# A change to a kernel

A Trainium2 kernel in raw Bass. Each change is traced through the code before it is run; then its result is given, and at the end why.

## The inputs

From the reference program:

~~~python
D_MODEL = 1024
BATCH = 1
SEQ = 256
DEPTH = 2
GRID_W = 64
CTX_LEN = 256
EPS = 1e-6
GLA_HEADS = 4
GLA_DV = D_MODEL // 2 // GLA_HEADS
GLA_DK = GLA_DV // 2
GLA_RANK = 16
GLA_NORMALIZER = 16.0
GLA_CHUNK = 64
CONV_CH = D_MODEL // 2
CONV_WIDTH = 31
ATT_HEAD_DIM = 128
ATT_HEADS = D_MODEL // ATT_HEAD_DIM
ATT_KV_HEADS = max(1, ATT_HEADS // 4)
ATT_BLOCK = 128
ROPE_THETA = 10000.0
MOE_GROUPS = 4
MOE_EXPERTS_PER_GROUP = 4
MOE_EXPERTS = MOE_GROUPS * MOE_EXPERTS_PER_GROUP
MOE_TOP_K = 2
MOE_HIDDEN = D_MODEL // 2
N_EVEN = (DEPTH + 1) // 2
N_ODD = DEPTH // 2
EVEN_SPLITS = [GLA_HEADS * GLA_DK, GLA_HEADS * GLA_DK, GLA_HEADS * GLA_DV, GLA_HEADS * GLA_DV,
               GLA_RANK, GLA_RANK, CONV_CH, CONV_CH]
EVEN_IN = int(sum(EVEN_SPLITS))
EVEN_MIX = GLA_HEADS * GLA_DV + CONV_CH
ODD_IN = (ATT_HEADS + 2 * ATT_KV_HEADS) * ATT_HEAD_DIM
ODD_MIX = ATT_HEADS * ATT_HEAD_DIM
kernel_name = "hybrid_gla_conv_gqa_hmoe_dit"
~~~

The reference program's inputs, by name, type and shape:

~~~text
x: float32 [1, 256, 1024]
c: float32 [1, 1024]
ctx: float32 [1, 256, 1024]
c_ctx: float32 [1024]
ada_w: float32 [2, 1024, 6144]
ada_b: float32 [2, 6144]
even_w_in: float32 [1, 1024, 2592]
even_dec_w_f: float32 [1, 16, 256]
even_dec_b_f: float32 [1, 256]
even_dec_w_b: float32 [1, 16, 256]
even_dec_b_b: float32 [1, 256]
even_gla_norm_g: float32 [1, 128]
even_conv_w: float32 [1, 31, 1, 512]
even_conv_b: float32 [1, 512]
even_conv_norm_g: float32 [1, 512]
even_conv_norm_b: float32 [1, 512]
even_w_out: float32 [1, 1024, 1024]
odd_w_in: float32 [1, 1024, 1536]
odd_q_norm_g: float32 [1, 128]
odd_k_norm_g: float32 [1, 128]
odd_w_out: float32 [1, 1024, 1024]
moe_w_group: float32 [2, 1024, 4]
moe_b_group: float32 [2, 4]
moe_w_router: float32 [2, 1024, 4, 4]
moe_b_router: float32 [2, 4, 4]
moe_w_gate: float32 [2, 16, 1024, 512]
moe_w_up: float32 [2, 16, 1024, 512]
moe_w_down: float32 [2, 16, 512, 1024]
final_norm_g: float32 [1024]
~~~

## The kernel

This version passes the check below. Parts that the changes do not touch are left out, as marked.

~~~python
from contextlib import ExitStack
import numpy as np
import concourse.bass as bass
from concourse import mybir
ALU = mybir.AluOpType
ACT = mybir.ActivationFunctionType
F32 = mybir.dt.float32
I32 = mybir.dt.int32
U32 = mybir.dt.uint32
AX_X = mybir.AxisListType.X
P = 128
D = 1024
KC = D // P
NT = 4
NLAT = 2
# ... lines 16 to 23 left out
HEADS, KV, HD = 8, 2, 128
NEXP, EPG = 16, 4
# ... lines 26 to 33 stand in the diff
NO_TOKEN = 2 * NT * P
SLOTS = 6
# ... lines 36 to 42 stand in the diff
C_END = C_SUM + NEXP + EPG
A_Q, A_K, A_V, A_R, A_U, A_MIX = 0, 1024, 2048, 4096, 6144, 6144 + NPT * 2 * SEG
A_END = A_MIX + 4096
M_H2, M_XG, M_XT, M_HID, M_HT, M_Y, M_SM = 0, 2048, 4096, 6144, 7168, 8192, 10240
O_Q, O_KV, O_QT, O_KT, O_P, O_PT, O_O = 0, 2048, 4096, 6144, 7168, 8192, 10240
ADA_GROUPS = ((0, 0, 2, (1,)), (0, 2, 4, (4,)), (1, 0, 6, (1, 4)))
def constant_table():
    t = np.zeros((P, C_END), np.float32)
    r = np.arange(P)
    same = (r[:, None] // CHUNK) == (r[None, :] // CHUNK)
# ... lines 53 to 69 left out
    for j in range(NLAT):
        t[:, C_COS + 64 * j:C_COS + 64 * j + 64] = np.cos(ang[j * P:(j + 1) * P])
        t[:, C_SIN + 64 * j:C_SIN + 64 * j + 64] = np.sin(ang[j * P:(j + 1) * P])
# ... lines 73 to 82 stand in the diff
    out = [("g", l, 0), ("u", l, 0)]
    for e in range(1, NE[l]):
# ... lines 85 to 101 left out
    at = {b: k for k, b in enumerate(freed)}
# ... lines 103 to 115 left out
    after = range(len(freed), len(freed) + 3)
    order = sorted(at, key=at.get)
    return [slot[b] for b in order] + [k % SLOTS for k in after], [nth[b] for b in order], [need[b] for b in order]
def hybrid_dit(nc, A, out):
    stream, loads, front = weight_stream()
    SLOT, NTH, NEED = ring_places(stream, loads, front)
    at = {b: i for i, b in enumerate(stream)}
    ctx = ExitStack()
    with ctx:
        def sb(name, shape, dt=F32):
            return ctx.enter_context(nc.sbuf_tensor(name, shape, dt))
        sems = {}
        def sem(name):
            if name not in sems:
                sems[name] = ctx.enter_context(nc.semaphore(name))
            return sems[name]
# ... lines 132 to 135 left out
        cst = sb("cst", [P, C_END])
        modT = sb("modT", [P, KC * 24])
        cpar = sb("cpar", [P, NPT, 35])
# ... lines 139 to 145 stand in the diff
        x = xh[:, 0:4 * D].rearrange("p (j n) -> p j n", j=NT)
        hT = xh[:, 4 * D:8 * D].rearrange("p (c n) -> p c n", c=KC)
# ... lines 148 to 151 left out
        ident = cst[:, C_ID:C_ID + P]
        ones = cst[:, C_ONE:C_ONE + P]
        eps = cst[:, C_EPS:C_EPS + 1]
        modrow = mla[:, :].rearrange("r (b n) -> r b n", b=2)
        def view(o, *dims):
            n = int(np.prod(dims))
            v = ar[:, o:o + n]
            if len(dims) == 2:
                v = v.rearrange("p (a b) -> p a b", a=dims[0])
            if len(dims) == 3:
                v = v.rearrange("p (a b c) -> p a b c", a=dims[0], b=dims[1])
            return v
# ... lines 164 to 183 left out
        att_sum = k_t
        res = view(A_U, 2, 512)
# ... lines 186 to 192 stand in the diff
        ohT = view(O_O, HEADS, 256)
        rt = view(O_PT, 4, 512)
        moff = [M_SM]
        def small(n):
            o = moff[0]
            moff[0] += n
            assert moff[0] <= A_END
            return ar[:, o:o + n]
        w_rt, r_bias = ar[:, M_XG:M_XG + KC * 32], ar[:, M_XG + KC * 32:M_XG + KC * 32 + 20]
        lg = small(NT * 20)
# ... lines 203 to 214 stand in the diff
        key_rows, key_diag = view(M_H2, 8, P), view(M_H2 + 8 * P, 8, P)
        half = 2 * NLAT * NTL
        assert half + NTL + 9 <= 2 * NT * NTL
# ... lines 218 to 222 left out
        first_hot = view(M_HID, 2, NT * CAP[0])
        key_hit = yb[:, :, 512:1024]
        posy, posy_early = sm[:, 16:24].bitcast(I32), sm[:, 8:16].bitcast(I32)
# ... lines 226 to 234 stand in the diff
        def arrived(eng, i):
            eng.wait_ge(arrival(i), 16 * NTH[i])
        def flat(i):
            return ring[:, SLOT[i], :] if SLOT[i] < SLOTS else beside[SLOT[i] - SLOTS]
        def blk(i):
            return flat(i).rearrange("p (c n) -> p c n", c=KC)
# ... lines 241 to 246 left out
        LAST = NEXP
        ATT_BANK, KET_BANK, O_BANK = ((0, 1, 2, 3), (4, 5, 6, 7)), ((4, 5), (1, 3)), ((0, 2), (4, 6))
        KV_BANK = (((4, 5), (1, 3)), ((1, 3), (5, 7)))
# ... lines 250 to 257 left out
        def wait_proj(eng, u):
# ... lines 259 to 261 left out
            elif n == 3:
                eng.wait_ge(sem("block_used"), at["ein", 0, kind] + 1)
# ... lines 264 to 267 left out
        def wait_oproj(eng, u):
            if oproj_last(u):
                eng.wait_ge(sem("block_used"), at["oin", 0, {"kv": 2, "q0": 0, "q1": 1}[OUNITS[u][0]]] + 1)
            else:
                eng.wait_ge(sem("oproj"), sum(1 for v in range(u + 1) if not oproj_last(v)))
        def wait_res(eng, l, u):
            n = NT if l == 0 else NLAT
            h, j = u // n, u % n
            if j == n - 1:
                eng.wait_ge(sem("block_used"), at["eout" if l == 0 else "oout", 0, h] + 1)
            else:
                eng.wait_ge(sem("res_ps"), (0 if l == 0 else 2 * (NT - 1)) + (n - 1) * h + j + 1)
        def wait_expert(eng, kind, l, e):
            if isinstance(e, int):
# ... lines 282 to 285 left out
                eng.wait_ge(sem("block_used"), at[kind, l, e] + 1)
            else:
                eng.wait_ge(sem("block_used"), 3 * e + (at[kind, l, 2] - 5))
# ... lines 289 to 291 left out
        def xgt_copy(l, p, k):
# ... lines 293 to 295 left out
            return (xgT[:, p, 4 * k:4 * k + 4, 0:n],
                    ps[:, 3 + k, 0:4 * n].rearrange("p (c n) -> p c n", c=4))
        Y_BANK = 3
# ... lines 299 to 304 stand in the diff
            n = (512, 256)[k]
            return yb[:, p, 512 * k:512 * k + n], ps[:, 5 + k, 0:n]
        def store_y(tile, p, done):
            to = y_rows.rearrange("(t s) n -> t s n", s=CAP[0])[tile, :, :]
            nc.scalar.dma_start(to[:, 0:768], yb[0:CAP[0], p, 0:768]).then_inc(done, 16)
            nc.scalar.dma_start(to[:, 768:D].rearrange("(g q) n -> q g n", g=3),
                                yb[CAP[0]:P, p, 0:768].rearrange("q (g n) -> q g n", g=3)).then_inc(done, 16)
# ... lines 312 to 314 left out
        GATE_BANK = {(0, 2): (0, 2), (0, 5): (5, 7), (1, 2): (5, 6), (1, 5): (7, 1)}
# ... lines 316 to 345 left out
        def _(sp):
            def src(b):
# ... lines 348 to 364 left out
            def load(i, s, wide=None):
                if NEED[i]:
                    sp.wait_ge(sem("block_used"), NEED[i])
                sp.dma_start(blk(i) if wide is None else wide, s).then_inc(arrival(i), 16)
            sp.dma_start(c_cols[:, 0, :], A["c"].rearrange("a (p c) -> p (a c)", c=KC)).then_inc(sem("c_in"), 16)
            sp.dma_start(c_cols[:, 1, :], A["c_ctx"].rearrange("(p c) -> p c", c=KC)).then_inc(sem("c_in"), 16)
            sp.dma_start(cst[:, :], A["consts"]).then_inc(sem("consts_in"), 16)
            def moe_stream(l):
                def expert_load(kind, e, to=None):
                    to = e if to is None else to
# ... lines 375 to 377 left out
                if l == 1:
                    sp.wait_ge(sem("block_used"), at["oin", 0, 1] + 1)
# ... lines 380 to 392 left out
                with sp.Fori(0, NEXP // 2 - 3) as t:
                    for kind, e in turn if l == 0 else turn[1:] + [("d", 5)]:
                        i = at[kind, l, e]
                        sp.wait_ge(sem("block_used"), NEED[i] + SLOTS * t)
# ... lines 397 to 410 left out
            def overflow_stream(l):
# ... lines 412 to 415 left out
                with sp.If(n > first):
                    with sp.Fori(first, n) as t:
                        e = sp.value_load(ov_e[:, bass.ds(t, 1)], min_val=0, max_val=NEXP - 1)
                        for k, kind in enumerate("gud"):
                            sp.wait_ge(sem("block_used"), i0 + k - SLOTS + 1)
                            sp.dma_start(flat(i0 + k), expert_src(kind, l, e))\
                              .then_inc(sem(f"ov_weights{l}"), 16)
                        sp.wait_ge(sem(f"ov_step{l}"), OV_STEPS[l] * (t - first) + OV_D)
                        sp.sem_inc(sem("waits_passed"), 1)
            for b in loads[:front]:
                load(at[b], src(b))
            for b in stream[front:at[("g", 0, 0)]]:
# ... lines 428 to 434 stand in the diff
                    sp.wait_ge(sem(f"yg_in{NT - 1}"), 32)
                load(at[b], src(b))
            moe_stream(1)
            overflow_stream(1)
            sp.wait_ge(sem("out_stored"), 16 * NLAT)
        @block.tensor
        def _(pe):
            def mm(o, l, r, start=True, stop=True):
                return nc.tensor.matmul(o, l, r, start=start, stop=stop)
            def ada_block(g, n):
# ... lines 445 to 456 left out
                m.then_inc(sem("block_used"), 1)
# ... lines 458 to 579 left out
                m.then_inc(sem("block_used" if n == 3 else "proj"), 1)
# ... lines 581 to 709 left out
                        m.then_inc(sem("block_used" if j == n_tiles - 1 else "res_ps"), 1)
                        if h == 1:
                            beside_out(l, j)
            def even_out():
# ... lines 714 to 717 left out
                for c in (4, 5, 6, 7, 0, 1, 2, 3):
# ... lines 719 to 722 left out
                    for j in range(NT):
                        m = nc.tensor.matmul(ps[:, j, :], mix[:, c, j * P:(j + 1) * P], blk(i)[:, c, :], start=(c == 4),
                                             stop=(c == 3), skip_group_check=True)
                        if c == 3:
                            m.then_inc(sem("block_used" if j == NT - 1 else "res_ps"), 1)
# ... lines 728 to 731 left out
                for j in range(NT):
# ... lines 733 to 735 left out
                    m.then_inc(sem("block_used" if j == NT - 1 else "res_ps"), 1)
                    beside_out(0, j)
            def rows_and_router(l):
# ... lines 739 to 758 left out
                if l == 1:
                    pe.wait_ge(sem("x_added"), 2 * NT + 2 * NLAT)
# ... lines 761 to 784 left out
                if l == 1:
                    pe.wait_ge(sem("h2_act"), NT + NLAT)
# ... lines 787 to 804 left out
            def do_product(l, p, up, w):
                bank = 1 if up else 0
                for c in range(KC):
                    if l == 0:
                        for g in range(3):
                            m = mm(ps[32 * g:32 * g + 32, bank, 0:3 * P], xgT[:, p, c, 32 * g:32 * g + 32],
                                   w[:, c, 0:3 * P], c == 0, c == KC - 1)
                        for g in range(3):
                            m = nc.tensor.matmul(ps[96:128, bank, g * P:(g + 1) * P], xgT[:, p, c, 32 * g:32 * g + 32],
                                                 w[:, c, 3 * P:HID], start=c == 0 and g == 0,
                                                 stop=c == KC - 1 and g == 2, skip_group_check=True)
                        continue
                    wv = w[:, c, :].rearrange("p (i k) -> p i k", k=4)
                    for g in range(2):
# ... lines 819 to 824 stand in the diff
                        return hidT[:, p, c, 32 * g:32 * g + 32]
                    for c in range(HC):
                        for g in range(3):
                            mm(ps[32 * g:32 * g + 32, 5, :], tokens(g, c), w[:, c, 0:512], c == 0, c == HC - 1)
                        for g in range(2):
                            nc.tensor.matmul(ps[96:128, 5, 256 * g:256 * g + 256], tokens(g, c), w[:, c, 768:D],
                                             start=c == 0 and g == 0, stop=c == HC - 1 and g == 1,
                                             skip_group_check=True)
                    for c in range(HC):
                        for g in range(3):
                            mm(ps[32 * g:32 * g + 32, 6, 0:256], tokens(g, c), w[:, c, 512:768], c == 0, c == HC - 1)
                        m = mm(ps[96:128, 6, 0:256], tokens(2, c), w[:, c, 768:D], c == 0, c == HC - 1)
                    return m
                for c in range(HC):
                    for h in range(2):
                        m = mm(ps[64 * h:64 * h + 64, Y_BANK, :], hidT[:, p, c % 2, 64 * (c // 2):64 * (c // 2) + 64],
                               w[:, c, h * 512:(h + 1) * 512], c == 0, c == HC - 1)
                return m
# ... lines 843 to 855 left out
            def gate_up(l, e, p, i, t, up):
                pe.wait_ge(arrival(i), 16 * NTH[i] + 16 * t)
                if not up:
                    if isinstance(e, int) and e == 0:
                        pe.wait_ge(sem("xgT_act"), l + 1)
                    if l == 0 or not (isinstance(e, int) and e == 0):
# ... lines 862 to 868 stand in the diff
                if not (isinstance(e, int) and e == 0):
                    if l == 0:
# ... lines 871 to 877 stand in the diff
                        m = nc.tensor.matmul(acc(j, h), mixw[64 * h:64 * h + 64, p, j * P:(j + 1) * P],
                                             yb[64 * h:64 * h + 64, p, 0:512], start=False, stop=True, skip_group_check=True)
                return m
            def mix_in(e, p):
                pe.wait_ge(sem("y_dve"), EB[1] + e + 1)
                do_mix(p).then_inc(sem("mixed"), 1)
            def key_spread():
                pe.wait_ge(sem("mix_src"), 2)
                pe.wait_ge(sem("hid_ready"), EB[1] + 1)
                mm(ps[:, 1, :], ones, key_diag[:, 0:4, :].rearrange("p a b -> p (a b)"))
                mm(ps[:, 3, :], ones, key_diag[:, 4:8, :].rearrange("p a b -> p (a b)")).then_inc(sem("mix_src_ps"), 1)
# ... lines 889 to 910 stand in the diff
                    first_xt()
# ... lines 912 to 919 left out
                    key_spread()
# ... lines 921 to 927 stand in the diff
                    down(l, e - 1, 1 - p, i + 2, t)
# ... lines 929 to 949 left out
            def overflow(l, n):
# ... lines 951 to 957 stand in the diff
                        pe.wait_ge(sem("y_act"), NEXP)
                        pe.wait_ge(sem("y_dve"), NEXP)
                    with pe.Fori(first, n) as k:
                        t = k - first
                        pe.wait_ge(sem(f"ov_step{l}"), OV_STEPS[l] * t + OV_XGT)
                        pe.wait_ge(sem(f"ov_weights{l}"), 48 * t + 48)
                        do_product(l, b, False, blk(i0))
                        do_product(l, b, True, blk(i0 + 1)).then_inc(sem(f"ov_step{l}"), 1)
                        pe.wait_ge(sem(f"ov_step{l}"), OV_STEPS[l] * t + OV_HIDT)
                        wd = flat(i0 + 2).rearrange("p (c n) -> p c n", c=HC)
                        do_down(l, b, wd).then_inc(sem(f"ov_step{l}"), 1)
# ... lines 969 to 982 left out
            def odd_mixer():
# ... lines 984 to 986 left out
                for u, (kind, j) in enumerate(OUNITS):
# ... lines 988 to 997 left out
                    m.then_inc(sem("block_used" if oproj_last(u) else "oproj"), 1)
# ... lines 999 to 1013 left out
                pe.wait_ge(sem("qkT_taken"), KV + NLAT)
                pe.wait_ge(sem("oproj_taken"), len(OUNITS))
                def score(u):
# ... lines 1017 to 1019 left out
                    mm(ps[:, u % 3, :], qhT[:, h, j * P:(j + 1) * P], khT[:, h // 4, :]).then_inc(sem("score_ps"), 1)
# ... lines 1021 to 1073 left out
        def _(act):
            chain = [0]
            def link(ins):
                chain[0] += 1
                ins.then_inc(sem("act_chain"), 1)
                act.wait_ge(sem("act_chain"), chain[0])
            A_ = nc.scalar.activation
            def gates(l, sections=(2, 5)):
                for s in sections:
                    for r in ((0, 1) if l == 0 else (0,)):
                        for h in range(2):
                            act.wait_ge(sem("gate_rows"), gate_unit(l, s, r, h) + 1)
                            to, bank = gb[:, gate_slot(l, s, r), h * 512:(h + 1) * 512], GATE_BANK[l, s][h]
# ... lines 1087 to 1089 left out
                            else:
                                A_(to, ps[:, bank, :], ACT.Copy).then_inc(sem("gate_taken"), 1)
            def mod_taken(g, bank):
                act.wait_ge(sem("mod_cols"), g + 1)
                o, w = MOD_AT[ADA_GROUPS[g][0], (0, 1, 0)[g]][:2]
                A_(modT[:, o:o + KC * w], ps[:, bank, 0:KC * w], ACT.Copy).then_inc(sem("mod_taken"), 1)
# ... lines 1096 to 1099 left out
            def first_norm():
# ... lines 1101 to 1107 left out
                A_(rstd[:, 0:NT], ss[:, 8:8 + NT], ACT.Sqrt).then_inc(sem("root_done"), 1)
# ... lines 1109 to 1124 left out
            def row_root(k, j):
# ... lines 1126 to 1130 left out
                A_(rstd[:, j:j + 1], ss[:, 8 + j:9 + j], ACT.Sqrt).then_inc(sem("root_done"), 1)
# ... lines 1132 to 1157 left out
            def first_xgt(l):
                act.wait_ge(sem("xgT_ps"), l + 1)
                wait_expert(act, "u", l, -2)
                A_(*xgt_copy(l, 0, 0), ACT.Copy).then_inc(sem("xgT_act"), 1)
            def silu(l, e, p):
# ... lines 1163 to 1175 stand in the diff
            def last_taken():
# ... lines 1177 to 1185 stand in the diff
                if l == 0:
                    last_taken()
# ... lines 1188 to 1196 left out
                n = act.value_load(ov_n, min_val=0, max_val=MAXOV)
                step(NEXP - 1, 1)
# ... lines 1199 to 1209 stand in the diff
                    with act.Fori(first, n) as k:
                        t = k - first
                        act.wait_ge(sem(f"ov_step{l}"), OV_STEPS[l] * t + OV_GU)
                        A_(hid[:, b, 0:hid_width(l)], ps[:, 0, 0:hid_width(l)], ACT.Silu).then_inc(sem(f"ov_step{l}"), 1)
# ... lines 1214 to 1249 left out
            def decays(pt):
                for d in range(2):
# ... lines 1252 to 1254 left out
                    A_(lastS[:, 2 * pt + d, :], end, ACT.Copy).then_inc(sem("last_ready"), 1)
# ... lines 1256 to 1269 left out
            def outputs_taken(pt):
                for hh in range(2):
                    h = 2 * pt + hh
                    act.wait_ge(sem("o_sum"), h + 1)
                    A_(mix[:, h, :], ps[:, O_BANK[pt][hh], :], ACT.Copy).then_inc(sem("o_copied"), 1)
# ... lines 1275 to 1328 left out
            def odd_mixer():
# ... lines 1330 to 1338 left out
                for u, (kind, j) in enumerate(OUNITS):
# ... lines 1340 to 1357 left out
                    elif kind != "kv" and j == NLAT - 1:
                        half = int(kind[1])
# ... lines 1360 to 1386 left out
            def query_columns(h4, j):
                act.wait_ge(sem("qkT_ps"), KV + 2 * h4 + j + 1)
                A_(qhT[:, 4 * h4:4 * h4 + 4, j * P:(j + 1) * P],
                   ps[:, 7 if h4 else 6 + j, :].rearrange("p (a b) -> p a b", a=4), ACT.Copy).then_inc(sem("qkT_taken"), 1)
# ... lines 1391 to 1397 left out
            def head_out(h):
                act.wait_ge(sem("oh_ps"), h + 1)
                A_(ohT[:, h, :], ps[:, 5 + h % 2, 0:256], ACT.Copy).then_inc(sem("oh_taken"), 1)
            for j in range(NT):
                src = A["x"] if j < NLAT else A["ctx"]
                act.dma_start(x[:, j, :], src[0, (j % 2) * P:(j % 2 + 1) * P, :]).then_inc(sem(f"x_in{j}"), 16)
            act.wait_ge(sem("c_in"), 32)
            act.wait_ge(sem("silu_zero"), 1)
            A_(silu_c[:, :, 10:12], c_cols[:, :, :].rearrange("p r c -> p c r"), ACT.Silu).then_inc(sem("silu_ready"), 1)
# ... lines 1407 to 1417 left out
            for j in range(NLAT):
                act.wait_ge(sem("sq_done"), SQBASE[3] + NLAT + j)
# ... lines 1420 to 1422 left out
                A_(rstd[:, j:j + 1], ss[:, 8 + j:9 + j], ACT.Sqrt).then_inc(sem("root_done"), 1)
# ... lines 1424 to 1427 left out
        def _(dve):
            chain = [0]
            def link(ins):
                chain[0] += 1
                ins.then_inc(sem("dve_chain"), 1)
                dve.wait_ge(sem("dve_chain"), chain[0])
            V = nc.vector
            def ada_added(g):
# ... lines 1436 to 1438 left out
                for h in range(2):
                    dve.wait_ge(sem("block_used"), ada_last(g, h) + 1)
# ... lines 1441 to 1448 left out
            def first_norm():
                dve.wait_ge(sem("sq_done"), NT)
                mean_square(NT, D, MS[0])
                for j in range(NT):
                    V.tensor_scalar(xn0[:, j, :], x[:, j, :], rstd[:, j:j + 1], None, ALU.mult).then_inc(sem("xn0_ready"), 1)
# ... lines 1454 to 1472 left out
            def combined_norm():
                def weighted(j):
                    dve.wait_ge(sem("y_scaled"), j + 1)
# ... lines 1476 to 1482 stand in the diff
                    dve.wait_ge(sem("mix_taken"), j + 1)
                def gated(j):
                    slot = 2 + (0 if j < NLAT else 1)
# ... lines 1486 to 1516 left out
            def router(l):
# ... lines 1518 to 1561 left out
                def r12(name):
                    return R[name][:, 0:2 * n].rearrange("p (k j) -> p k j", k=2)
# ... lines 1564 to 1574 left out
                link(V.tensor_reduce(r12("ek"), r32("t12"), AX_X, ALU.add))
                V.tensor_scalar(r12("ne"), r12("ek"), -1.0, float(NEXP - 1), ALU.mult, ALU.add)
                link(V.tensor_tensor(r32("lower"), experts_row, r12("ek").unsqueeze(3).to_broadcast([P, 2, n, 16]), ALU.is_lt))
                dve.wait_ge(sem("ranks"), l + 1)
                cap = CAP[l]
# ... lines 1580 to 1586 left out
                for e in range(2 - l):
                    hot = pick if l == 1 else first_hot[:, e, :].rearrange("p (j n) -> p j n", j=NT)
# ... lines 1589 to 1595 left out
                V.tensor_reduce(r12("r12"), r32("t12"), AX_X, ALU.add)
# ... lines 1597 to 1603 left out
                link(V.tensor_tensor(ct, R["r12"][:, 0:2 * n].unsqueeze(2).to_broadcast([P, 2 * n, MAXOV]),
                                     thr.to_broadcast([P, 2 * n, MAXOV]), ALU.is_ge))
# ... lines 1606 to 1614 stand in the diff
                V.tensor_tensor(slot_hot[:, 0:2 * n, :], ps[:, 1, 384:512].unsqueeze(1).to_broadcast([P, 2 * n, P]),
                                R["sl"][:, 0:2 * n].unsqueeze(2).to_broadcast([P, 2 * n, P]), ALU.is_equal)
# ... lines 1617 to 1622 left out
                py = r12("py") if l == 0 else key_cols[:, 0:4].rearrange("p (k j) -> p k j", k=2)
# ... lines 1624 to 1632 left out
            def weights_and_overflow(l):
# ... lines 1634 to 1644 left out
                if l == 0:
                    py = R["py"].rearrange("p (k j) -> p k j", k=2)
# ... lines 1647 to 1650 left out
                    link(V.scalar_tensor_tensor(posy_early, not_now, 4096.0, R["py"], ALU.mult, ALU.add))
                    link(V.scalar_tensor_tensor(not_now, R["tile"], float(EARLY), last_w, ALU.is_lt, ALU.add))
                    V.scalar_tensor_tensor(now3[:, :, 0:2], not3[:, :, 0:2], 4096.0, py[:, :, 0:2], ALU.mult, ALU.add)
                    V.scalar_tensor_tensor(now3[:, :, 2:4], last3[:, :, 2:4], 4096.0, py[:, :, 2:4], ALU.mult, ALU.add)\
# ... lines 1655 to 1663 stand in the diff
                for d in (1, 2, 4, 8):
                    link(V.tensor_copy(b[:, 0:d], a[:, 0:d]))
                    link(V.tensor_tensor(b[:, d:16], a[:, d:16], a[:, 0:16 - d], ALU.add))
                    a, b = b, a
                link(V.tensor_copy(ov_n, a[0:1, 15:16]))
# ... lines 1669 to 1675 stand in the diff
                if l == 1:
                    link(V.tensor_copy(key_cols[:, 4:8].rearrange("p (k j) -> p k j", k=2),
                                       sm[:, 0:8].rearrange("p (k j) -> p k j", k=2)[:, :, 0:n]))
                    for b in range(2):
                        dve.wait_ge(sem(f"h2_stored{b}"), 8 * (NT + NLAT))
                    V.tensor_tensor(key_diag, ident.unsqueeze(1).to_broadcast([P, 8, P]),
                                    key_cols.unsqueeze(2).to_broadcast([P, 8, P]), ALU.mult).then_inc(sem("mix_src"), 1)
# ... lines 1683 to 1689 stand in the diff
                V.scalar_tensor_tensor(key_hit[:, p, :], key_rows[:, 0:4, :].rearrange("p a b -> p (a b)"), col,
# ... lines 1691 to 1694 left out
            def gated_y(p):
                return V.tensor_tensor(yb[:, p, 0:512], ps[:, Y_BANK, :], gb[:, 1, 0:512], ALU.mult)
# ... lines 1697 to 1708 stand in the diff
                    for r in range(3):
                        cols = hid[32 * r:32 * r + 32, p, 0:3 * P].rearrange("s (q i c) -> s q c i", q=3, c=HC)
                        for q in range(3):
                            V.transpose(hidT[32 * q:32 * q + 32, p, :, 32 * r:32 * r + 32], cols[:, q, :, :])
                    for g in range(3):
                        m = V.transpose(hidT[96:P, p, :, 32 * g:32 * g + 32],
                                        hid[96:P, p, g * P:(g + 1) * P].rearrange("s (i c) -> s c i", c=HC))
                    return m
                for r in range(4):
                    cols = hid[32 * r:32 * r + 32, p, 0:256].rearrange("s (q i c) -> s q c i", q=4, c=2)
                    for q in range(4):
                        m = V.transpose(hidT[32 * q:32 * q + 32, p, 0:2, 32 * r:32 * r + 32], cols[:, q, :, :])
                return m
# ... lines 1722 to 1745 stand in the diff
                    first_xgt()
# ... lines 1747 to 1750 left out
                if l == 1:
                    dve.wait_ge(sem("mix_src_ps"), 2)
# ... lines 1753 to 1759 stand in the diff
                    if not last:
                        rows_turned(l, e + 1, 1 - p)
# ... lines 1762 to 1782 left out
            def overflow(l, n):
                first, b = 1 - l, 1 - l
                with dve.If(n > first):
# ... lines 1786 to 1792 stand in the diff
                        dve.wait_ge(sem(f"ov_step{l}"), OV_STEPS[l] * t + OV_HID)
                        do_hidden_t(l, b).then_inc(sem(f"ov_step{l}"), 1)
                        dve.wait_ge(sem(f"ov_step{l}"), OV_STEPS[l] * t + OV_D)
                        if l == 0:
                            dve.wait_ge(sem("y_stored1"), 256)
# ... lines 1798 to 1804 stand in the diff
            def residual(l, n_tiles, base):
                for h in range(2):
# ... lines 1807 to 1872 left out
            def decayed(pt):
                for d in range(2):
                    for k, (dst, src) in enumerate(((q_t[pt], qT), (k_t[pt], kT))):
                        dve.wait_ge(sem("qk_exp"), 4 * pt + 2 * d + k + 1)
                        V.tensor_tensor(dst[:, d, :], dst[:, d, :], src[:, pt, :], ALU.mult).then_inc(sem("qk_ready"), 1)
# ... lines 1878 to 1900 left out
            def recurrence(pt):
                dve.wait_ge(sem("dec_ready"), 2 * pt + 2)
                for k in range(7):
                    for d in range(2):
# ... lines 1905 to 1907 left out
                        src = ps[:, KV_BANK[pt][d][n % 2], (n // 2) * P:(n // 2 + 1) * P]
# ... lines 1909 to 2043 left out
        def _(pool):
            chain = [0]
            def link(ins):
                chain[0] += 1
                ins.then_inc(sem("pool_chain"), 1)
                pool.wait_ge(sem("pool_chain"), chain[0])
# ... lines 2050 to 2083 left out
                    pool.wait_ge(sem("xgT_dve"), EB[l] + e - 1 - l)
# ... lines 2085 to 2102 left out
                    pool.wait_ge(sem("xgT_dve"), EB[l] + NEXP - l)
# ... lines 2104 to 2136 left out
                        pool.wait_ge(sem("block_used"), at["u" if j == 2 else "d", 0, LAST] + 1)
# ... lines 2138 to 2146 left out
            small = [(par_rows[0:31, :], A["even_conv_w"].rearrange("a w b n -> (a w b) n")),
# ... lines 2148 to 2169 left out
                    pool.wait_ge(sem("block_used"), at["u", 0, 2] + 1)
# ... lines 2171 to 2206 left out
~~~

## The check

Each version is built for the chip and then run in the instruction-level simulator with its race detector on. The run must end, and the outputs must be finite and agree with the reference within bounds. A version can fail by a data race, a semaphore race, a deadlock, NaN or inf, wrong values, a read of memory that it has not written, or a refusal by the build. The simulator fills memory that was never written with NaN and refuses most reads of bytes that still belong to an earlier tile. The race detector takes semaphore waits and drains, with what follows from them, as order. Queue order serves between TensorE's matmuls and transposes, except in the row-tile case below; on another engine it does not order a compute instruction's write after an earlier compute instruction's read, whatever the distance. It also counts as data races, when nothing orders them, two engines on one PSUM bank and 32-partition quadrant, reads included; two matmuls from different row tiles of one tiling mode into one bank and quadrant; and two Pool instructions in which different Q7 cores both read or both write the same 16 partitions, the cores being counted from each operand's start partition. A wait on an engine's compute instruction covers its earlier compute instructions. Most reads of SBUF or PSUM bytes last written under another tensor's name are refused, padding included.

## Change 1, to the kernel above

~~~diff
--- before.py
+++ after.py
@@ -26,8 +26,10 @@
 HID = 512
 HC = HID // P
 CAP = (96, 64)
-MAXOV = 10
-assert max((2 * n * P - 2) // cap for n, cap in zip((NT, NLAT), CAP)) == MAXOV
+NARROW = 32
+FULL = 2 * NT * P // (CAP[0] + NARROW + 1)
+MAXOV = 2 * FULL + (2 * NT * P - FULL * (CAP[0] + NARROW + 1) > CAP[0])
+assert MAXOV >= (2 * NLAT * P - 2) // CAP[1]
 NTL = NEXP + MAXOV + 1
 NE = (NEXP + 1, NEXP)
 EPS = 1e-6
@@ -36,7 +38,7 @@
 BW = KC * 512
 GRID_W = 64
 C_ID, C_LO, C_UP, C_ONE, C_TRI, C_COS, C_SIN = 0, 128, 256, 384, 512, 640, 768
-C_EPS, C_W4, C_E, C_OVI, C_TOK, C_SEL = 896, 897, 901, 917, 933, 937
+C_EPS, C_W4, C_E, C_TOK, C_SEL = 896, 897, 901, 917, 921
 C_ADD = C_SEL + 12
 C_THR = C_ADD + 3
 C_SUM = C_THR + 2 * MAXOV
@@ -73,10 +75,11 @@
     t[:, C_EPS] = EPS
     t[:, C_W4:C_W4 + 4] = [4, 3, 2, 1]
     t[:, C_E:C_E + NEXP] = np.arange(NEXP)
-    t[:, C_OVI:C_OVI + 16] = np.arange(16)
     t[:, C_TOK:C_TOK + NT] = r[:, None] + P * np.arange(NT)[None, :] - NO_TOKEN
     for l in range(2):
         t[:, C_THR + MAXOV * l:C_THR + MAXOV * (l + 1)] = CAP[l] * np.arange(1, MAXOV + 1)
+        if l == 0:
+            t[:, C_THR + 1:C_THR + MAXOV] -= CAP[0] - NARROW
     return t
 BESIDE = (("u", 0, 2), ("g", 1, 2), ("u", 1, 2))
 def moe_blocks(l):
@@ -139,7 +142,7 @@
         silu_c = sb("silu_c", [P, KC, 42])
         ss = sb("ss", [P, 16])
         rstd = sb("rstd", [P, 16])
-        sm = sb("sm", [P, 64])
+        sm = sb("sm", [P, 60])
         ps = ctx.enter_context(nc.psum_tensor("ps", [P, 8, 512], F32))
         h2_rows = nc.dram_tensor("h2_rows", (NT * P, D), F32, kind="Internal").ap()
         y_rows = nc.dram_tensor("y_rows", ((NEXP + MAXOV) * CAP[0], D), F32, kind="Internal").ap()
@@ -186,7 +189,7 @@
         h2s, xg, xgT = view(M_H2, 2, D), view(M_XG, 2, D), view(M_XT, 2, KC, P)
         hid, hidT, yb = view(M_HID, 2, HID), view(M_HT, 2, HC, P), view(M_Y, 2, D)
         yg = [hflat[:, 0:2048].rearrange("p (k n) -> p k n", k=2), modrow, view(M_XT, 2, D), view(M_HID, 2, D)]
-        last_mix = view(M_H2, 3, 512)
+        last_mix = view(M_H2, 512)
         q_tok, kv_tok = view(O_Q, 2, D), view(O_KV, NT, 512)
         qhT, khT = view(O_QT, HEADS, 256), view(O_KT, KV, 512)
         prob, probT = view(O_P, 2, 512), view(O_PT, 2, NT, 256)
@@ -203,12 +206,12 @@
         R = {k: small(NT * n) for k, n in dict(
             gm=1, ge=4, gx=4, gs=1, pg=1, eq=4, sc=4, mx=1, ohg=4, el=4, m1=1, oh1=4, e2=4, m2=1,
             oh2=4, dd=1, ex=1, dn=1, rd=1, M12=32, MM=20, t12=32, lower=32,
-            ek=2, r12=2, kk=2, ke=2, sl=2, ne=2, xk=2, tile=2, py=2, tmp=16).items()}
+            ek=2, r12=2, kk=2, ke=2, sl=2, ne=2, xk=2, tile=2, py=2, pb=2, tmp=16).items()}
         nov, inc, inc2 = (small(NEXP) for _ in range(3))
         cmp_c, cmp_t, ov_t = small(NEXP * MAXOV), small(2 * NT * MAXOV), small(17 * MAXOV)
         tile_hot = small(2 * NT * NTL)
         slot_hot = view(M_Y, 2 * NT, P)
-        last_hot = small(NT * CAP[0]).rearrange("p (j n) -> p j n", j=NT)
+        last_hot = small(NT * NARROW).rearrange("p (j n) -> p j n", j=NT)
         last_w, not_now = small(2 * NT), small(2 * NT)
         logitsT = view(M_Y + 2 * NT * P, 512)
         w1, w2 = sm[:, 0:4], sm[:, 4:8]
@@ -226,9 +229,9 @@
         EARLY = NEXP - 2
         idx = sm[:, 24:24 + NTL].bitcast(I32)
         idxc = sm[:, 24 + NTL:26 + NTL].bitcast(I32)
-        ov_n = sm[0:1, 53:54].bitcast(I32)
-        ov_e = sm[0:1, 54:54 + MAXOV].bitcast(I32)
-        assert 26 + NTL <= 53 and 54 + MAXOV <= 64
+        ov_n = sm[0:1, 26 + NTL:27 + NTL].bitcast(I32)
+        ov_e = small(MAXOV)[0:1, :].bitcast(I32)
+        assert 27 + NTL <= 60 and MAXOV <= NEXP
         block = ctx.enter_context(nc.Block())
         def arrival(i):
             return sem(f"block_in{min(SLOT[i], SLOTS)}")
@@ -299,6 +302,8 @@
         IDX_BANK = (0, 3)
         def acc(j, h):
             return ps[:, 4 + 2 * j + h, :]
+        def narrow(l, e):
+            return l == 0 and isinstance(e, int) and e == LAST
         def hid_width(l):
             return 3 * P if l == 0 else HID // 2
         def y_copy(p, k):
@@ -428,7 +433,7 @@
                 load(at[b], src(b))
             moe_stream(0)
             for b in stream[at[("d", 0, LAST)] + 1:at[("g", 1, 0)]]:
-                if b == ("oin", 0, 0):
+                if b == ("oin", 0, 2):
                     for p in range(2):
                         sp.wait_ge(sem(f"y_stored{p}"), 256)
                 if b == ("oout", 0, 0):
@@ -819,6 +824,18 @@
                         m = mm(ps[64 * g:64 * g + 64, bank, 0:256], xgT[:, p, c, 0:64],
                                wv[:, :, 2 * g:2 * g + 2], c == 0, c == KC - 1)
                 return m
+            def narrow_product(p, up, w):
+                for c in range(KC):
+                    for q in range(4):
+                        m = mm(ps[32 * q:32 * q + 32, int(up), 0:P], xgT[:, p, c, 0:NARROW],
+                               w[:, c, q * P:(q + 1) * P], c == 0, c == KC - 1)
+                return m
+            def narrow_down(p, w):
+                for c in range(HC):
+                    for q in range(4):
+                        m = mm(ps[32 * q:32 * q + 32, 5, 0:256], hidT[:, p, c, 0:NARROW],
+                               w[:, c, 256 * q:256 * q + 256], c == 0, c == HC - 1)
+                return m
             def do_down(l, p, w):
                 if l == 0:
                     def tokens(g, c):
@@ -862,7 +879,10 @@
                         pe.wait_ge(sem("xgT_dve"), EB[l] + e + 1 - l)
                 if not (isinstance(e, int) and e == 0 and l == 0):
                     pe.wait_ge(sem("hid_ready" if up else "silu_done"), EB[l] + e)
-                do_product(l, p, up, blk(i)).then_inc(sem("block_used"), 1)
+                if narrow(l, e):
+                    narrow_product(p, up, blk(i)).then_inc(sem("block_used"), 1)
+                else:
+                    do_product(l, p, up, blk(i)).then_inc(sem("block_used"), 1)
             def down(l, e, p, i, t):
                 pe.wait_ge(arrival(i), 16 * NTH[i] + 16 * t)
                 pe.wait_ge(sem("hidT_ready"), EB[l] + e + 1)
@@ -871,7 +891,10 @@
                         pe.wait_ge(sem("y_act"), e)
                     pe.wait_ge(sem("y_dve"), EB[l] + e)
                 wd = flat(i).rearrange("p (c n) -> p c n", c=HC)
-                do_down(l, p, wd).then_inc(sem("block_used"), 1)
+                if narrow(l, e):
+                    narrow_down(p, wd).then_inc(sem("block_used"), 1)
+                else:
+                    do_down(l, p, wd).then_inc(sem("block_used"), 1)
             def do_mix(p):
                 for j in range(NLAT):
                     for h in range(2):
@@ -889,22 +912,22 @@
             def last_turned():
                 pe.wait_ge(sem("mix_src"), 1)
                 for j in range(NT):
-                    nc.tensor.transpose(ps[0:96, 7, j * P:(j + 1) * P], last_hot[:, j, 0:96], ident)
-                    for g, b in enumerate((7, 5, 6)):
-                        m = mm(ps[96:P, b, j * P:(j + 1) * P], last_hot[:, j, 32 * g:32 * g + 32], ident)
+                    for q in range(4):
+                        m = mm(ps[32 * q:32 * q + 32, 7, j * P:(j + 1) * P], last_hot[:, j, :], ident)
                 m.then_inc(sem("mix_src_ps"), 1)
             def mix_rows(j):
                 if j == 0:
-                    pe.wait_ge(sem("y_act"), NE[0])
                     pe.wait_ge(sem("y_dve"), NE[0])
                 if j >= 2:
                     pe.wait_ge(sem("mix_taken"), j - 1)
                 b, cols = 4 + 2 * (j % 2), slice(j * P, (j + 1) * P)
-                mm(ps[:, b, :], last_mix[0:96, 0, cols], yb[0:96, 0, 0:512])
-                mm(ps[:, b + 1, 0:256], last_mix[0:96, 0, cols], yb[0:96, 0, 512:768])
-                for g in range(3):
-                    m = mm(ps[:, b + 1, 256:512], last_mix[96:P, g, cols], yb[96:P, 0, 256 * g:256 * g + 256], g == 0, g == 2)
-                m.then_inc(sem("mixed"), 1)
+                for half in range(2):
+                    if half:
+                        pe.wait_ge(sem("mixed"), 2 * j + 1)
+                    for q in (half, 2 + half):
+                        part = slice(32 * q, 32 * q + 32)
+                        m = mm(ps[:, b + q // 2, 256 * half:256 * half + 256], last_mix[part, cols], yb[part, 0, 0:256])
+                    m.then_inc(sem("mixed"), 1)
             def experts(l):
                 pe.wait_ge(sem("h2_act"), NT + NLAT if l else NT)
                 if l == 0:
@@ -921,7 +944,7 @@
                 def step(e, p, i, t):
                     gate_up(l, e, p, i, t, False)
                     if isinstance(e, int) and e == 1:
-                        pe.wait_ge(sem("mix_src_taken"), 4 + 2 * l)
+                        pe.wait_ge(sem("mix_src_taken"), 1 + 2 * l)
                     elif l == 1:
                         mix_in(e - 2, p)
                     gate_up(l, e, p, i + 1, t, True)
@@ -951,7 +974,7 @@
                 i0, b = OV_PLACE[l], 1 - l
                 first = 1 - l
                 if l == 1:
-                    pe.wait_ge(sem("mixed"), NT + NEXP)
+                    pe.wait_ge(sem("mixed"), 2 * NT + NEXP)
                 with pe.If(n > first):
                     if l == 0:
                         pe.wait_ge(sem("hid_ready"), NE[0])
@@ -1163,13 +1186,12 @@
                 wait_expert(act, "g", l, e)
                 if not (isinstance(e, int) and e < 2 and l == 0):
                     act.wait_ge(sem("hidT_ready"), EB[l] + e - 1)
-                A_(hid[:, p, 0:hid_width(l)], ps[:, 0, 0:hid_width(l)], ACT.Silu).then_inc(sem("silu_done"), 1)
+                hw = P if narrow(l, e) else hid_width(l)
+                A_(hid[:, p, 0:hw], ps[:, 0, 0:hw], ACT.Silu).then_inc(sem("silu_done"), 1)
             def y_half(e, p):
                 wait_expert(act, "d", 0, e)
                 y_free(act, e, p)
                 A_(*y_copy(p, 0), ACT.Copy).then_inc(sem("y_act"), 1)
-                if isinstance(e, int) and e == LAST:
-                    return
                 act.wait_ge(sem("y_act"), e + 1)
                 act.wait_ge(sem("y_dve"), e + 1)
                 store_y(e, p, sem(f"y_stored{p}"))
@@ -1177,9 +1199,7 @@
                 act.wait_ge(sem("mix_src_ps"), 1)
                 for b in range(2):
                     act.wait_ge(sem(f"h2_stored{b}"), 8 * NT)
-                A_(last_mix[0:96, 0, :], ps[0:96, 7, :], ACT.Copy).then_inc(sem("mix_src_taken"), 1)
-                for g, b in enumerate((7, 5, 6)):
-                    A_(last_mix[96:P, g, :], ps[96:P, b, :], ACT.Copy).then_inc(sem("mix_src_taken"), 1)
+                A_(last_mix, ps[:, 7, :], ACT.Copy).then_inc(sem("mix_src_taken"), 1)
             def experts(l):
                 first_xgt(l)
                 silu(l, 0, 0)
@@ -1199,11 +1219,7 @@
                 if l == 0:
                     step(LAST, 0)
                 overflow(l, n)
-                if l == 0:
-                    A_(rstd[:, 15:16], eps, ACT.Sqrt)
-                    y_half(LAST, 0)
-                else:
-                    A_(rstd[:, 15:16], eps, ACT.Sqrt)
+                A_(rstd[:, 15:16], eps, ACT.Sqrt)
             def overflow(l, n):
                 first, b = 1 - l, 1 - l
                 with act.If(n > first):
@@ -1476,7 +1492,7 @@
                     link(V.scalar_tensor_tensor(yg[j][:, 0, :], yg[j][:, 1, :], w2[:, j:j + 1], yg[j][:, 0, :],
                                                 ALU.mult, ALU.add))
                 def last_added(j):
-                    dve.wait_ge(sem("mixed"), j + 1)
+                    dve.wait_ge(sem("mixed"), 2 * j + 2)
                     b = 4 + 2 * (j % 2)
                     V.tensor_tensor(yg[j][:, 0, :], yg[j][:, 0, :], ps[:, b:b + 2, :].rearrange("p a b -> p (a b)"), ALU.add)\
                         .then_inc(sem("mix_taken"), 1)
@@ -1606,9 +1622,13 @@
                 V.tensor_reduce(r12("xk"), r32("t12"), AX_X, ALU.add)
                 link(V.tensor_reduce(R["kk"][:, 0:2 * n], ct, AX_X, ALU.add))
                 V.scalar_tensor_tensor(r12("sl"), r12("kk"), -float(cap), r12("r12"), ALU.mult, ALU.add)
+                if l == 0:
+                    V.tensor_scalar(r12("pb"), r12("kk"), 2.0, float(CAP[0] - NARROW), ALU.is_ge, ALU.mult)
                 V.tensor_tensor(r12("ke"), r12("kk"), r12("ek"), ALU.add)
                 link(V.tensor_tensor(r12("xk"), r12("xk"), r12("ne"), ALU.add))
                 link(V.scalar_tensor_tensor(r12("xk"), r12("kk"), 0.0, r12("xk"), ALU.is_gt, ALU.mult))
+                if l == 0:
+                    V.tensor_tensor(r12("sl"), r12("sl"), r12("pb"), ALU.add)
                 link(V.tensor_tensor(r12("tile"), r12("xk"), r12("ke"), ALU.add))
                 th = tile_hot[:, 0:2 * n * NTL].rearrange("p (t k) -> p t k", t=2 * n)
                 th4 = tile_hot[:, 0:2 * n * NTL].rearrange("p (k j t) -> p k j t", k=2, t=NTL)
@@ -1655,9 +1675,9 @@
                         .then_inc(sem("positions"), 1)
                     dve.wait_ge(sem("positions"), 1)
                     link(V.tensor_tensor(last_w, last_w, sm[:, 0:2 * NT], ALU.mult))
-                    hot = slot_hot[:, :, 0:CAP[0]]
-                    link(V.tensor_tensor(hot, hot, last_w.unsqueeze(2).to_broadcast([P, 2 * NT, CAP[0]]), ALU.mult))
-                    V.tensor_tensor(last_hot, slot_hot[:, 0:NT, 0:CAP[0]], slot_hot[:, NT:2 * NT, 0:CAP[0]], ALU.add)\
+                    hot = slot_hot[:, :, 0:NARROW]
+                    link(V.tensor_tensor(hot, hot, last_w.unsqueeze(2).to_broadcast([P, 2 * NT, NARROW]), ALU.mult))
+                    V.tensor_tensor(last_hot, slot_hot[:, 0:NT, 0:NARROW], slot_hot[:, NT:2 * NT, 0:NARROW], ALU.add)\
                         .then_inc(sem("mix_src"), 1)
                 a, b = inc, inc2
                 link(V.tensor_copy(a, nov))
@@ -1669,7 +1689,7 @@
                 tv = ov_t[0:1, 0:16 * MAXOV].rearrange("p (i k) -> p i k", k=16)
                 te = ov_t[0:1, 16 * MAXOV:17 * MAXOV]
                 link(V.tensor_tensor(tv, a[0:1, :].unsqueeze(1).to_broadcast([1, MAXOV, 16]),
-                                     cst[0:1, C_OVI:C_OVI + MAXOV].unsqueeze(2).to_broadcast([1, MAXOV, 16]), ALU.is_le))
+                                     cst[0:1, C_E:C_E + MAXOV].unsqueeze(2).to_broadcast([1, MAXOV, 16]), ALU.is_le))
                 link(V.tensor_reduce(te, tv, AX_X, ALU.add))
                 link(V.tensor_scalar(te, te, float(NEXP - 1), None, ALU.min))
                 V.tensor_copy(ov_e, te).then_inc(sem("routed"), 1)
@@ -1683,7 +1703,7 @@
             def mix_weights(e, p):
                 first = isinstance(e, int) and e < 2
                 if not first:
-                    dve.wait_ge(sem("mixed"), NT + e - 1)
+                    dve.wait_ge(sem("mixed"), 2 * NT + e - 1)
                 do_mix_weights(e, p)
             def do_mix_weights(e, p):
                 col = slot_col[:, e:e + 1] if isinstance(e, int) else slot_col[:, bass.ds(e, 1)]
@@ -1697,12 +1717,17 @@
             def first_xgt():
                 dve.wait_ge(sem("xgT_ps"), 1)
                 V.tensor_copy(*xgt_copy(0, 0, 1)).then_inc(sem("xgT_dve"), 1)
-            def do_rows_turned(l, p):
-                for g in range(CAP[l] // 32):
+            def do_rows_turned(l, p, n):
+                for g in range(n // 32):
                     slots = slice(32 * g, 32 * g + 32)
                     for q in range(4):
                         m = V.transpose(xgT[32 * q:32 * q + 32, p, :, slots],
                                         xg[slots, p, :].rearrange("s (c q i) -> s q c i", c=KC, q=4)[:, q, :, :])
+                return m
+            def narrow_hidden_t(p):
+                for q in range(4):
+                    part = slice(32 * q, 32 * q + 32)
+                    m = V.transpose(hidT[part, p, :, 0:NARROW], hid[part, p, 0:P].rearrange("s (i c) -> s c i", c=HC))
                 return m
             def do_hidden_t(l, p):
                 if l == 0:
@@ -1722,24 +1747,28 @@
             def rows_turned(l, e, p):
                 dve.wait_ge(sem(f"xg_in{p}"), 16 * (XGB[l][p] + 1 - l * (1 - p)) + 8 * (e - p))
                 wait_expert(dve, "u", l, e - 2)
-                do_rows_turned(l, p).then_inc(sem("xgT_dve"), 1)
+                do_rows_turned(l, p, NARROW if narrow(l, e) else CAP[l]).then_inc(sem("xgT_dve"), 1)
             def hidden(l, e, p):
                 dve.wait_ge(sem("silu_done"), EB[l] + e + 1)
                 wait_expert(dve, "u", l, e)
-                hw = hid_width(l)
+                hw = P if narrow(l, e) else hid_width(l)
                 V.tensor_tensor(hid[:, p, 0:hw], hid[:, p, 0:hw], ps[:, 1, 0:hw], ALU.mult).then_inc(sem("hid_ready"), 1)
             def hidden_t(l, e, p):
                 dve.wait_ge(sem("hid_ready"), EB[l] + e + 1)
                 wait_expert(dve, "d", l, e - 2)
-                do_hidden_t(l, p).then_inc(sem("hidT_ready"), 1)
+                if narrow(l, e):
+                    narrow_hidden_t(p).then_inc(sem("hidT_ready"), 1)
+                else:
+                    do_hidden_t(l, p).then_inc(sem("hidT_ready"), 1)
             def y_half(l, e, p):
                 wait_expert(dve, "d", l, e)
                 if l == 0:
                     y_free(dve, e, p)
-                    V.tensor_copy(*y_copy(p, 1)).then_inc(sem("y_dve"), 1)
+                    to, src = (yb[:, p, 0:256], ps[:, 5, 0:256]) if narrow(l, e) else y_copy(p, 1)
+                    V.tensor_copy(to, src).then_inc(sem("y_dve"), 1)
                 else:
                     if not (isinstance(e, int) and e < 2):
-                        dve.wait_ge(sem("mixed"), NT + e - 1)
+                        dve.wait_ge(sem("mixed"), 2 * NT + e - 1)
                     gated_y(p).then_inc(sem("y_dve"), 1)
             def experts(l):
                 if l == 0:
@@ -1753,7 +1782,7 @@
                     for k, b in enumerate((1, 3)):
                         V.tensor_copy(key_rows[:, 4 * k:4 * k + 4, :].rearrange("p a n -> p (a n)"), ps[:, b, :])\
                             .then_inc(sem("mix_src_taken"), 1)
-                    dve.wait_ge(sem("mix_src_taken"), 6)
+                    dve.wait_ge(sem("mix_src_taken"), 3)
                 def step(e, p, last=False):
                     if l == 1:
                         mix_weights(e - 1, 1 - p)
@@ -1786,7 +1815,7 @@
                     with dve.Fori(first, n) as k:
                         t = k - first
                         dve.wait_ge(sem(f"ov_xg{l}"), 16 * t + 16)
-                        do_rows_turned(l, b).then_inc(sem(f"ov_step{l}"), 1)
+                        do_rows_turned(l, b, CAP[l]).then_inc(sem(f"ov_step{l}"), 1)
                         dve.wait_ge(sem(f"ov_step{l}"), OV_STEPS[l] * t + OV_SILU)
                         hw = hid_width(l)
                         V.tensor_tensor(hid[:, b, 0:hw], hid[:, b, 0:hw], ps[:, 1, 0:hw], ALU.mult).then_inc(sem(f"ov_step{l}"), 1)
@@ -1798,7 +1827,7 @@
                             V.tensor_copy(*y_copy(1, 0))
                             V.tensor_copy(*y_copy(1, 1)).then_inc(sem("ov_step0"), 1)
                         else:
-                            dve.wait_ge(sem("mixed"), NT + NEXP)
+                            dve.wait_ge(sem("mixed"), 2 * NT + NEXP)
                             do_mix_weights(k + NEXP, 0)
                             gated_y(0).then_inc(sem("ov_step1"), 1)
                             dve.wait_ge(sem("ov_step1"), OV_MIX * t + OV_MIX)
~~~

### Trace

1. Hunks in order.
 - Constants: `NARROW`, `FULL`, a new `MAXOV`; `C_OVI` dropped; layer-0 thresholds from the second on lowered by 64.
 - Buffers: `sm` 64 to 60 columns; `last_mix` is now [P,512]; `R` gains `pb`; `last_hot` shrinks to NT*32; `ov_n` moves inside `sm`; `ov_e` moves into the arena `ar`.
 - `narrow(l, e)` is added. SP's `y_stored` wait moves to block ("oin",0,2).
 - PE: `narrow_product` (banks 0 and 1), `narrow_down` (bank 5), their dispatch, `last_turned` (bank 7), `mix_rows` (banks 4 to 7, two `mixed` increments per tile), and counts of `mix_src_taken` and `mixed`.
 - ACT: narrow silu, no `y_half(LAST)`, one `last_taken` copy.
 - DVE: `pb`, narrow `hot`, `C_E` for `C_OVI`, narrow turns and copies, and new `mixed` and `mix_src_taken` counts.

2. Sizes. FULL = 1024 // 129 = 7. Seven experts at 129 assignments give 14 overflow tiles, and 1024 - 903 = 121 > 96 gives one more, so MAXOV = 15. Layer 1 needs 510 // 64 = 7, so that assert holds. NTL = 16 + 15 + 1 = 32. `idx` is sm 24..55, `idxc` 56..57 and `ov_n` 58, so 27 + 32 = 59 <= 60. 15 <= 16 lets `C_E`, which holds 0..15, replace `C_OVI`. The row count (16+15)*96 = 2976 stays under the 4096 marker. `half + NTL + 9` = 128 + 32 + 9 = 169 <= 256.

3. Does the arena still fit? The printed small areas were 80 + 784 + 48 + 160 + 80 + 170 + 216 + 384 + 16 = 1938 columns. They become 80 + 792 + 48 + 240 + 120 + 255 + 256 + 128 + 16 + 15 = 1950. Growth is 12 columns. `A_END` depends on `SEG` and `NPT`, whose definitions are left out, so the total cannot be formed. `cst` loses 6 columns (-16 + 10) and `sm` loses 4.

4. Is the slot arithmetic right? Thresholds are 96, 128, 224, ... A token at rank 100 has kk = 1 and sl = 100 - 96 = 4, pb = 0. Rank 127 gives sl = 31, inside the narrow tile. Rank 130 has kk = 2: 130 - 192 + 64 = 2. Rank 224 has kk = 3: 224 - 288 + 64 = 0. Tile LAST is the first overflow tile of the first overflowing expert, hence kk = 1, at most 32 tokens. Later experts' kk = 1 tiles use 32 of a full tile's 96 slots, which is harmless.

5. Is `pb` ordered on the DVE? The Trainium skill's VectorE page warns that a same-engine read-after-write needs a wait. `kk` is written inside `link`, so `sl` and `pb` read it finished. Two `link` calls on `xk` follow before `V.tensor_tensor(r12("sl"), r12("sl"), r12("pb"), ALU.add)`, and a wait covers earlier instructions. The next `link`, on `tile`, covers this add before `slot_hot` reads `sl`.

6. `ov_e` in the arena: who else owns those bytes? Counting printed areas it sits about 1935 columns past 10240. `ohT` spans 10240..12287, so attention may overwrite it. SP reads layer 0's entries to choose weights; those DMAs' semaphores gate PE's products, and attention follows layer 0's combination, so the writes come after the reads. Layer 1's entries are rewritten by `V.tensor_copy(ov_e, te).then_inc(sem("routed"), 1)`, after `ohT` is used up. Some reader lines are left out. Same `ar` tensor name, so no foreign-name read.

7. Narrow products. For each c, four matmuls put token rows 0..31 times columns q*128.. into quadrant q of bank 0 or 1. Is the start flag clearing a neighbour's group? The Trainium skill's PSUM page makes the zero region bank by written quadrant, and each group has its own quadrant. All contract over 128 rows, so only column tiles differ, which may share a bank.

8. Narrow hidden layout. hid[32q+s, 4i+c] is hidden unit 128q + 4i + c. The transpose puts it at hidT[32q+i, c, s], that is unit 4*partition + c. The full path's `(q i c)` gives the same mapping, so `wd` matches. ACT writes 128 columns, DVE multiplies 128, and `narrow_hidden_t` reads 128: no unwritten byte. Only xg[0:32] is turned, and only columns 0..31 of `xgT` and `hidT` are read.

9. Narrow down. Quadrant q of bank 5 receives output columns 256q..256q+255, and DVE copies `ps[:, 5, 0:256]` to `yb[:, 0, 0:256]`. Is ACT's tile-15 read of bank 5 finished? `down` for e = 16 waits `y_act` 16 and `y_dve` 16: yes. `y_act` now stops at 16; its printed 17 wait was in `mix_rows` and is removed. The early return in `y_half` is unreachable without the LAST call, so its removal changes nothing.

10. `last_turned`: last_hot[:, j, 0:32] against the identity yields slot rows by token columns, repeated in four quadrants of bank 7, 4*128 = 512 columns. One ACT copy takes all of it after the `h2_stored` waits. `mix_src_taken` becomes 1; layer 1 adds 2, giving 3. PE waits 1 + 2*l and DVE 3: consistent.

11. `mix_rows`, j = 0: q = 0 writes bank 4 columns 0..255 and q = 2 writes bank 5 columns 0..255; the second increments `mixed` to 1. Do row tiles meet in one bank? q = 1 returns to bank 4 with another row tile, but only after `pe.wait_ge(sem("mixed"), 2 * j + 1)`, a completion wait that covers q = 0 too. q = 3 does likewise in bank 5, and `mixed` is 2. j = 1 uses banks 6 and 7 (3, then 4). j = 2 waits `mix_taken` 1, which DVE posts after `mixed` 2. j = 3 ends at 8. The start flag for q = 1 clears bits, not data, and nothing accumulates on q = 0's columns. Output columns 256q land at bank b + q//2, offset 256*(q%2): correct.

12. Are earlier readers of banks 5 and 6 finished for `mix_rows`? `y_dve` 17 is DVE's narrow copy after the narrow down; it covers DVE's earlier reads. ACT's were covered in step 9. Operands: last_mix was acquired at PE's e = 1 wait; yb quadrants start at 0, 32, 64 and 96 in both operands, legal row tiles.

13. `mixed` base. Layer 0 now gives 8. Layer 1 waits read 2*NT + e - 1 and 2*NT + NEXP, in mix_weights, y_half and both overflow sides, and DVE's `last_added` waits 2j + 2. No printed wait keeps the old base.

14. SP's moved wait: each `y_stored` reaches 8 tiles * 32 = 256 from tiles 0..15. These need no "oin" block, so no cycle arises wherever block 2 falls in the stream. Its position in `stream` is left out.

15. Empty LAST tile: its weights are zero and stale xg rows from tile 14 are finite, so the product contributes zero. DVE's narrow y copy overwrites yb page 0 only after `y_free(dve, e, p)`, whose body is left out.

16. Weighing. No printed line yields a fault. The riskiest new access is q = 1 into bank 4 after q = 0 from another row tile, closed by the wait on `mixed` 2j+1. Remaining risk lies in arena space, `ov_e`'s unseen readers and any unseen `mixed` wait. The forecast is a pass.

Verdict before the run: it passes the check (chance of passing: 79 in 100).

### Result

The version passed the check. It also gave the right result on a Trainium2 chip.

## Why change 1 passed

A near version failed with a data race:

~~~text
PsumBankConflict: PSUM bank conflict (core 0): PE WRITE(ps) and the earlier PE WRITE(ps) both use PSUM bank 4, partitions 0-31, and nothing orders them: the earlier instruction is PE instruction #3051 and engine PE is only synchronized with PE instructions through #3050. PSUM collision: two Tensor Engine matmuls from different row tiles (stationary operands at SBUF partitions 0 and 32, tiling mode 32x128) write the same PSUM bank quadrant (partitions 0-127 and 0-127) without ordering. The PE array runs different row tiles of one tiling mode concurrently; on trn2 this is NRT error 1004 (PSUM_COLLISION) at 4 or more fp32 columns per matmul and silently wrong sums at 1-2 columns.
[cut]
~~~

From that version to this one:

~~~diff
--- before.py
+++ after.py
@@ -922,8 +922,11 @@
                     pe.wait_ge(sem("mix_taken"), j - 1)
                 b, cols = 4 + 2 * (j % 2), slice(j * P, (j + 1) * P)
-                for q in range(4):
-                    part = slice(32 * q, 32 * q + 32)
-                    m = mm(ps[:, b + q // 2, 256 * (q % 2):256 * (q % 2) + 256], last_mix[part, cols], yb[part, 0, 0:256])
-                m.then_inc(sem("mixed"), 1)
+                for half in range(2):
+                    if half:
+                        pe.wait_ge(sem("mixed"), 2 * j + 1)
+                    for q in (half, 2 + half):
+                        part = slice(32 * q, 32 * q + 32)
+                        m = mm(ps[:, b + q // 2, 256 * half:256 * half + 256], last_mix[part, cols], yb[part, 0, 0:256])
+                    m.then_inc(sem("mixed"), 1)
             def experts(l):
                 pe.wait_ge(sem("h2_act"), NT + NLAT if l else NT)
@@ -972,5 +975,5 @@
                 first = 1 - l
                 if l == 1:
-                    pe.wait_ge(sem("mixed"), NT + NEXP)
+                    pe.wait_ge(sem("mixed"), 2 * NT + NEXP)
                 with pe.If(n > first):
                     if l == 0:
@@ -1490,5 +1493,5 @@
                                                 ALU.mult, ALU.add))
                 def last_added(j):
-                    dve.wait_ge(sem("mixed"), j + 1)
+                    dve.wait_ge(sem("mixed"), 2 * j + 2)
                     b = 4 + 2 * (j % 2)
                     V.tensor_tensor(yg[j][:, 0, :], yg[j][:, 0, :], ps[:, b:b + 2, :].rearrange("p a b -> p (a b)"), ALU.add)\
@@ -1701,5 +1704,5 @@
                 first = isinstance(e, int) and e < 2
                 if not first:
-                    dve.wait_ge(sem("mixed"), NT + e - 1)
+                    dve.wait_ge(sem("mixed"), 2 * NT + e - 1)
                 do_mix_weights(e, p)
             def do_mix_weights(e, p):
@@ -1766,5 +1769,5 @@
                 else:
                     if not (isinstance(e, int) and e < 2):
-                        dve.wait_ge(sem("mixed"), NT + e - 1)
+                        dve.wait_ge(sem("mixed"), 2 * NT + e - 1)
                     gated_y(p).then_inc(sem("y_dve"), 1)
             def experts(l):
@@ -1825,5 +1828,5 @@
                             V.tensor_copy(*y_copy(1, 1)).then_inc(sem("ov_step0"), 1)
                         else:
-                            dve.wait_ge(sem("mixed"), NT + NEXP)
+                            dve.wait_ge(sem("mixed"), 2 * NT + NEXP)
                             do_mix_weights(k + NEXP, 0)
                             gated_y(0).then_inc(sem("ov_step1"), 1)
~~~

The place most likely to break is `mix_rows`. Each tile now issues four matmuls with 32-row operands, `last_mix[part, cols]` and `yb[part, 0, 0:256]`, from row tiles starting at partitions 0, 32, 64 and 96. Parts 0 and 1 write bank `b`, parts 2 and 3 bank `b + 1`, all 128 partitions each.

Disjoint columns do not help. The Trainium skill's PSUM page says two TensorE writes from different row tiles of one tiling mode into one bank and quadrant collide, and queue order does not separate them.

The passing version issues parts 0 and 2 first, in different banks, and ends them with an increment of `mixed`. `pe.wait_ge(sem("mixed"), 2 * j + 1)` then holds parts 1 and 3 until that increment, which also covers part 0.

The near version ran `for q in range(4):` with one increment after the loop. Its message names PE writes to bank 4 from stationary operands at partitions 0 and 32 in tiling mode 32x128, synchronized only through #3050 where #3051 was needed: parts 0 and 1 of a tile using bank 4.

Two increments per tile change every later count: `last_added` waits 2j + 2, and the layer-1 waits start from `2 * NT`.

The trace in hindsight. Step 11 decided it: it asked whether row tiles meet in one bank and closed that with the `mixed` wait. Step 13 recounted the doubled base, which agrees with all five changed later waits. Recomputed: FULL 7, MAXOV 15, NTL 32, `sm` 59 of 60 columns, arena 1938 to 1950, layer 0's final `mixed` 8. Steps 3, 6, 14 and 15 rested partly on left-out lines: the arena end, readers of `ov_e`, the order of `stream`, and the body of `y_free`. The passing run settles the space doubt and shows no race or deadlock reported there; the chip run gave the right result.

To carry over. When a matmul is split into 32-row pieces at different start partitions, check every pair that writes one PSUM bank and quadrant for a completion wait between them, even with disjoint columns; if that wait adds increments, recount every later wait on the semaphore.
